# A change to a kernel

A Trainium2 kernel in Tile for eight cores. Each change is traced through the code before it is run; then its result is given, and at the end why.

## The inputs

From the reference program:

~~~python
D_MODEL = 2048
BATCH = 1
SEQ = 1024
DEPTH = 1
DEC_BATCH = 1
DEC_SEQ = 256
PAST_LEN = 128
GRID_W = 64
NA_HEADS = 8
NA_HEAD_DIM = 128
NA_WIDTH = NA_HEADS * NA_HEAD_DIM
NA_WIN_ROWS = 8
NA_WIN_COLS = 16
ML_HEADS = 4
ML_HEAD_DIM = 256
ML_WIDTH = ML_HEADS * ML_HEAD_DIM
ML_CHUNK = 64
ML_CONV_W = 5
MIX_WIDTH = NA_WIDTH + ML_WIDTH
N_GATE_COLS = 2 * 2 * ML_HEADS
PROJ_COLS = 4 * NA_WIDTH + 5 * ML_WIDTH + N_GATE_COLS
RMS_EPS = 1e-6
kernel_name = 'hymba_na2d_mlstm_bidir_encoder'
_drawn_inputs = setup_float32
def setup_float32(seed: int = 0) -> dict:
    key = jax.random.key(0)
    ks = jax.random.split(key, 12)
    nrm = jax.random.normal
    x_prompt = nrm(ks[0], (BATCH, SEQ, D_MODEL), jnp.float32)
    x_sample = nrm(ks[1], (DEC_BATCH, DEC_SEQ, D_MODEL), jnp.float32)
    ln_w = 1.0 + 0.02 * nrm(ks[2], (DEPTH, D_MODEL), jnp.float32)
    w_in = nrm(ks[3], (DEPTH, D_MODEL, PROJ_COLS), jnp.float32) * (D_MODEL ** -0.5)
    na_rpb = 0.1 * nrm(ks[4], (DEPTH, NA_HEADS, 2 * NA_WIN_ROWS - 1, 2 * NA_WIN_COLS - 1), jnp.float32)
    ml_conv_w = nrm(ks[5], (DEPTH, ML_CONV_W, 2 * ML_WIDTH), jnp.float32) * (ML_CONV_W ** -0.5)
    ml_conv_b = 0.02 * nrm(ks[6], (DEPTH, 2 * ML_WIDTH), jnp.float32)
    ig_b = 0.1 * nrm(ks[7], (DEPTH, 2, 1, ML_HEADS), jnp.float32)
    fg_b = jnp.linspace(3.0, 6.0, ML_HEADS, dtype=jnp.float32)[None, None, None, :] + 0.1 * nrm(ks[8], (DEPTH, 2, 1, ML_HEADS), jnp.float32)
    ml_gate_b = jnp.concatenate([ig_b, fg_b], axis=2)
    ml_norm_w = 1.0 + 0.02 * nrm(ks[9], (DEPTH, ML_WIDTH), jnp.float32)
    w_out = nrm(ks[10], (DEPTH, MIX_WIDTH, D_MODEL), jnp.float32) * (MIX_WIDTH ** -0.5)
    final_norm_w = 1.0 + 0.02 * nrm(ks[11], (D_MODEL,), jnp.float32)
    return {'x_prompt': x_prompt, 'x_sample': x_sample, 'ln_w': ln_w, 'w_in': w_in, 'na_rpb': na_rpb,
            'ml_conv_w': ml_conv_w, 'ml_conv_b': ml_conv_b, 'ml_gate_b': ml_gate_b, 'ml_norm_w': ml_norm_w,
            'w_out': w_out, 'final_norm_w': final_norm_w}
def setup_float32(seed=0):
    import zlib
    import numpy as np
    out = dict(_drawn_inputs(seed))
    spreads = {}
    factors = {'ln_w': 6.038, 'na_rpb': 7.48, 'ml_conv_b': 8.0, 'ml_norm_w': 8.0, 'final_norm_w': 2.903}
    for name, (base, spread) in spreads.items():
        noise = np.random.default_rng([zlib.crc32(name.encode()), seed]).standard_normal(out[name].shape)
        drawn = base * np.exp(spread * noise) if base else spread * noise
        out[name] = __import__('jax').numpy.asarray(drawn.astype(out[name].dtype))
    for name, factor in factors.items():
        out[name] = (out[name] * factor).astype(out[name].dtype)
    return out
def setup_inputs():
    return {k: jnp.asarray(v).astype(jnp.bfloat16) for k, v in setup_float32(0).items()}
~~~

## The kernel

This version passes the check below. Parts that the changes do not touch are left out, as marked.

~~~python
import math
import concourse.tile as tile
import concourse.bass as bass
from concourse import mybir
from concourse.masks import make_identity
from concourse.libnrt import PhysicalAddress, get_dma_mask_from_physical, logical_to_physical_core_id
from concourse.kernels.custom_comms.operand import DstId, remote_transfer
A = mybir.AluOpType
F = mybir.ActivationFunctionType
AX = mybir.AxisListType
bf = mybir.dt.bfloat16
f32 = mybir.dt.float32
G8 = [list(range(8))]
LN64 = math.log(64.0)
NEG = -1.0e30
TT = 1280
NCH = [(0, 512), (512, 512), (1024, 256)]
POOL = mybir.EngineType.Pool
def engines(src, dst, taken, count):
    free = get_dma_mask_from_physical(src, dst) & ~taken
    mine = [e for e in range(16) if free >> e & 1][:count]
    assert len(mine) == count
    return sum(1 << e for e in mine)
def input_shard_spec():
    return {
        "na_rpb": (None, ("core_a", "core_b", "hbm"), None, None),
        "ml_gate_b": (None, None, None, ("core_a", "core_b")),
        "ml_norm_w": (None, ("core_a", "core_b", "hbm")),
    }
def kernel(tc, ins, outs):
# ... lines 31 to 33 left out
    V, S, P, Q, T = nc.vector, nc.scalar, nc.gpsimd, nc.sync, nc.tensor
# ... lines 35 to 39 left out
    d_rs = nc.dram_tensor("d_rs", [TT], f32)
    d_g2 = nc.dram_tensor("d_g2", [2, TT], f32)
    d_rpb = nc.dram_tensor("d_rpb", [15, 128], bf)
    with tc.sbuf_pool(name="sb", bufs=1) as sb, tc.psum_pool(name="pj", bufs=8) as pj, \
            tc.manual_schedule(engines={mybir.EngineType.PE, mybir.EngineType.SP}):
        def tl(shape, dt, name, tag=None, bufs=None):
            kw = {}
            if tag is not None:
                kw["tag"] = tag
            if bufs is not None:
                kw["bufs"] = bufs
            return sb.tile(shape, dt, name=name, **kw)
        def ps_tile(name):
            return pj.tile([128, 512], f32, name=name, tag="pj")
        def tp_tile(name):
            return pj.tile([128, 512], f32, name=name, tag="pj")[:].bitcast(bf)
# ... lines 56 to 62 left out
        with nc.allow_non_contiguous_dma(reason="small"):
            S.dma_start(out=lnb[:], in_=ins["ln_w"][0].rearrange("(k p) -> p k", p=128))
        V.tensor_copy(out=lnw[:], in_=lnb[:])
# ... lines 66 to 82 left out
        with nc.allow_non_contiguous_dma(reason="gate columns"):
            Q.dma_start(out=w3a[:, :, 256:272], in_=w_in[:, :, 9216:9232])
        Q.dma_start(out=w3a[:, :, 0:128], in_=w_in[:, :, bass.ds(pid * 128 + 2048, 128)])
        idb = tl([128, 128], bf, "idb")
# ... lines 87 to 100 left out
        P.tensor_tensor(out=ss[:], in0=ss[:], in1=nhalf[:, 0:2], op=A.pow)
# ... lines 102 to 111 left out
        with nc.allow_non_contiguous_dma(reason="small"):
# ... lines 113 to 118 left out
        cw = tl([128, 2, 6], f32, "cw")
        V.tensor_copy(out=cw[:], in_=cwb[:])
        mnw = tl([128, 1], f32, "mnw")
        V.tensor_copy(out=mnw[:], in_=mnb[:])
        rsb = tl([128, TT], f32, "rsb")
        rs = tl([128, 10], f32, "rs")
        with nc.allow_non_contiguous_dma(reason="small"):
# ... lines 126 to 137 left out
        with nc.allow_non_contiguous_dma(reason="toeplitz"):
# ... lines 139 to 141 left out
        V.tensor_scalar(out=rs2[:], in0=rs[:], scalar1=0.5, scalar2=None, op0=A.mult)
# ... lines 143 to 153 left out
        rawq = rawt[:, 2560:5120].bitcast(f32)
        nq = tl([128, 2, TT], bf, "nq")
        rwn = tl([128, 2, 1286], bf, "rwn", tag="rw", bufs=1)
        P.memset(rwn[:, :, 0:2], 0.0)
        P.memset(rwn[:, :, 1026:1028], 0.0)
        P.memset(rwn[:, :, 1284:1286], 0.0)
        for i in range(2):
            for n, (o, l) in enumerate(NCH):
                po = o + (2 if n < 2 else 4)
                if n == 1:
                    V.tensor_copy(out=raw[:, i, o:o + l], in_=p1[i][n])
                else:
                    S.activation(raw[:, i, o:o + l], p1[i][n], F.Copy)
                V.tensor_tensor(out=rwn[:, i, po:po + l], in0=raw[:, i, o:o + l], in1=rsb[:, o:o + l], op=A.mult)
        for n, (o, l) in enumerate(NCH):
            if n == 1:
                V.tensor_copy(out=rawq[:, o:o + l], in_=p1[2][n])
            else:
                S.activation(rawq[:, o:o + l], p1[2][n], F.Copy)
        vv = tl([128, 10, 258], bf, "vv")
        P.memset(vv[:, :, 256:257], 1.0)
        gt = tl([128, 10, 16], f32, "gt")
        for b in range(10):
            p3 = ps_tile(f"p3_{b}")
            for k in range(16):
                T.matmul(p3[:, 0:272], lhsT=xT[:, k, b * 128:(b + 1) * 128], rhs=w3a[:, k, :], start=(k == 0), stop=(k == 15))
            S.activation(vv[:, b, 0:256], p3[:, 0:256], F.Copy, scale=rs[:, b:b + 1])
            S.activation(gt[:, b, :], p3[:, 256:272], F.Copy, scale=rs[:, b:b + 1])
        w3b = tl([128, 16, 384], bf, "w3b", tag="w1", bufs=1)
        for i, base in enumerate((7168, 8192)):
            Q.dma_start(out=w3b[:, :, i * 128:(i + 1) * 128], in_=w_in[:, :, bass.ds(pid * 128 + base, 128)])
        woa = tl([128, 6, 2048], bf, "woa")
        for k in range(6):
            Q.dma_start(out=woa[:, k, :], in_=w_out[:, k, :])
        acc = tl([128, 2, 1282], f32, "acc", tag="big", bufs=1)
        ag = tl([128, 2, TT], bf, "ag", tag="wt", bufs=1)
        qk = tl([128, 4, TT], bf, "qk", tag="qk", bufs=1)
        def conv(i, after=None):
            S.activation(acc[:, i, :], rwn[:, i, 0:1282], F.Identity, bias=cw[:, i, 5:6], scale=cw[:, i, 0:1])
            for j in range(1, 5):
                one = V.scalar_tensor_tensor(out=acc[:, i, :], in0=rwn[:, i, j:j + 1282], scalar=cw[:, i, j:j + 1], in1=acc[:, i, :],
                                             op0=A.mult, op1=A.add)
                if after is not None and j == 1:
                    tc.add_manual_dep(one.ins, after.ins.name, mybir.DependencyInfo(mybir.DependencyClass.NoSync, mybir.DependencyReason.DATA),
                                      reason="gates first")
            th = tl([128, 1282], f32, f"th{i}", tag="t5", bufs=2)
            S.activation(th[:], acc[:, i, :], F.Tanh, scale=0.5)
            V.scalar_tensor_tensor(out=ag[:, i, 0:1024], in0=th[:, 0:1024], scalar=1.0, in1=acc[:, i, 0:1024], op0=A.add, op1=A.mult)
            V.scalar_tensor_tensor(out=ag[:, i, 1024:1280], in0=th[:, 1026:1282], scalar=1.0, in1=acc[:, i, 1026:1282], op0=A.add, op1=A.mult)
        conv(0)
        V.scalar_tensor_tensor(out=nq[:, 0, :], in0=rawq, scalar=128.0 ** -0.5, in1=rsb[:], op0=A.mult, op1=A.mult)
        def nak(n):
            o, l = NCH[n]
            p2 = ps_tile(f"p2_{n}")
            for k in range(16):
                T.matmul(p2[:, 0:l], lhsT=w2[:, k, 0:128], rhs=xT[:, k, o:o + l], start=(k == 0), stop=(k == 15))
            V.tensor_tensor(out=nq[:, 1, o:o + l], in0=p2[:, 0:l], in1=rsb[:, o:o + l], op=A.mult)
        sgt = tl([128, TT], bf, "sgt")
        def s4(n):
            o, l = NCH[n]
            p4 = ps_tile(f"p4_{n}")
            for k in range(16):
                T.matmul(p4[:, 0:l], lhsT=w2[:, k, 128:256], rhs=xT[:, k, o:o + l], start=(k == 0), stop=(k == 15))
            gx = tl([128, 1282], f32, f"gx{n}", tag="t5", bufs=2)
            V.tensor_tensor(out=gx[:, 0:l], in0=p4[:, 0:l], in1=rsb[:, o:o + l], op=A.mult)
            S.activation(gx[:, 512:512 + l], gx[:, 0:l], F.Tanh, scale=0.5)
            V.scalar_tensor_tensor(out=sgt[:, o:o + l], in0=gx[:, 512:512 + l], scalar=1.0, in1=gx[:, 0:l], op0=A.add, op1=A.mult)
        mb = tl([128, 16, 64], bf, "mb")
        flip = tl([128, 128], bf, "flip", tag="mt", bufs=2)
# ... lines 223 to 225 left out
        for i in range(2):
            pf = ps_tile(f"pf{i}")
            T.matmul(pf[:], lhsT=flip[:], rhs=mr[:, i * 8:(i + 1) * 8, :].rearrange("p s c -> p (s c)"), start=True, stop=True)
            S.activation(mb[:, i * 8:(i + 1) * 8, :].rearrange("p s c -> p (s c)"), pf[:], F.Copy)
# ... lines 230 to 236 left out
        P.tensor_copy(out=mi[:], in_=mb[:, 3:12, :])
        P.memset(mi[0:64, 8:9, :], NEG)
        P.memset(mi[64:128, 0:1, :], NEG)
        oz = tl([128, 10, 128], bf, "oz")
        def ozb(b):
            p5 = ps_tile(f"p5_{b}")
            for k in range(16):
                T.matmul(p5[:, 0:256], lhsT=xT[:, k, b * 128:(b + 1) * 128], rhs=w3b[:, k, 0:256], start=(k == 0), stop=(k == 15))
            tz = tl([128, 1282], f32, f"tz{b}", tag="t5", bufs=2)
            S.activation(tz[:, 0:256], p5[:, 0:256], F.Tanh, scale=rs2[:, b:b + 1])
            V.scalar_tensor_tensor(out=tz[:, 128:256], in0=tz[:, 128:256], scalar=1.0, in1=p5[:, 128:256], op0=A.add, op1=A.mult)
            V.scalar_tensor_tensor(out=oz[:, b, :], in0=tz[:, 0:128], scalar=1.0, in1=tz[:, 128:256], op0=A.add, op1=A.mult)
        callt = tl([128, 5160], bf, "callt", tag="call", bufs=1)
        call = callt[:].rearrange("p (d c r e) -> p d c r e", d=2, c=10, r=2)
        def score(c):
            sl = slice(c * 128, (c + 1) * 128)
            pS = ps_tile(f"pS{c}")
            for r in range(2):
                T.matmul(pS[:, 0:128], lhsT=qkv[:, 1, r, sl], rhs=qkv[:, 0, r, sl], start=(r == 0), stop=(r == 1))
            V.tensor_tensor(out=wt[:, :, sl], in0=pS[:, 0:128].unsqueeze(1).to_broadcast([128, 2, 128]), in1=wt[:, :, sl], op=A.mult)
        orders = [([0, 1, 2, 3, 4, 5, 6, 7], [7, 6, 5, 4, 3, 2, 1, 0]), ([8, 9], [9, 8])]
        steps = [(d, o[st], o[st + 1], st) for seq in orders for st in range(len(seq[0]) - 1) for d, o in enumerate(seq)]
        kws, cfs = {}, {}
        def kwk(i):
            d, c, nx, st = steps[i]
            sl = slice(c * 128, (c + 1) * 128)
            pK = tp_tile(f"pK{i}")
            for r in range(2):
                T.transpose(pK[:, r * 128:(r + 1) * 128], qkv[:, 1, r, sl], idb[:])
            kw = tl([128, 256], bf, f"kw{i}", tag="kw", bufs=4)
            if d == 0:
                V.tensor_scalar(out=kw[:], in0=pK[:, 0:256], scalar1=ka[:, d, c:c + 1], scalar2=None, op0=A.mult)
            else:
                S.activation(kw[:], pK[:, 0:256], F.Copy, scale=ka[:, d, c:c + 1])
            kws[i] = kw
        def upd(i):
            d, c, nx, st = steps[i]
            kw = kws.pop(i)
            pU = ps_tile(f"pU{i}")
            for r in range(2):
                T.matmul(pU[:, r * 129:(r + 1) * 129], lhsT=kw[:, r * 128:(r + 1) * 128], rhs=vv[:, c, 128:257], start=True, stop=True)
            cf = tl([128, 258], f32, f"cf{i}", tag=f"cf{d}", bufs=2)
            if st == 0:
                V.tensor_copy(out=cf[:], in_=pU[:, 0:258])
            else:
                V.scalar_tensor_tensor(out=cf[:], in0=cfs[d][:], scalar=gdec[:, d, c:c + 1], in1=pU[:, 0:258], op0=A.mult, op1=A.add)
            cfs[d] = cf
            S.activation(call[:, d, nx].rearrange("p r e -> p (r e)"), cf[:], F.Copy)
        hsb = tl([128, 10, 128], f32, "hsb", tag="ag", bufs=1)
        hss = tl([128, 10], f32, "hss")
        firsts = [(0, 8), (7, 9)]
        def outc(c):
            sl = slice(c * 128, (c + 1) * 128)
            pN = ps_tile(f"pN{c}")
            for d in range(2):
                o = pN[:, d * 129:(d + 1) * 129]
                inter = c not in firsts[d]
                if inter:
                    for r in range(2):
                        T.matmul(o, lhsT=qs[d][:, r, sl], rhs=call[:, d, c, r, :], start=(r == 0), stop=False)
                T.matmul(o, lhsT=wt[:, d, sl], rhs=vv[:, c, 128:257], start=not inter, stop=True)
            pv = pN[:, 0:258].rearrange("p (d e) -> p d e", d=2)
            dn = tl([128, 2], f32, f"dn{c}", tag="dn", bufs=2)
            S.activation(dn[:], pv[:, :, 128], F.Abs)
            V.tensor_tensor(out=dn[:], in0=dn[:], in1=en[:, :, c], op=A.max)
            V.reciprocal(dn[:], dn[:])
            h0 = tl([128, 128], f32, f"h0{c}", tag="h0", bufs=2)
            S.activation(h0[:], pN[:, 0:128], F.Copy, scale=dn[:, 0:1])
            V.scalar_tensor_tensor(out=hsb[:, c, :], in0=pN[:, 129:257], scalar=dn[:, 1:2], in1=h0[:], op0=A.mult, op1=A.add)
            S.activation(h0[:], hsb[:, c, :], F.Square, accum_out=hss[:, c:c + 1])
        atA = tl([128, 8, 96], bf, "atA")
        atB = tl([128, 8, 64], bf, "atB")
        def na_keys(t):
            if t in (0, 1):
                return 0, 512, 7 - 2 * t
            if t in (6, 7):
                return 512, 512, 15 - 2 * t
            if t < 8:
                return (2 * t - 4) * 64, 576, None
            return 1024, 256, 7 - 2 * (t - 8)
        prs, pts = {}, {}
        def na1(t):
            k0, nk, a = na_keys(t)
            sx = tl([128, 640], f32, f"sx{t}", tag="sx", bufs=2)
            st2 = tl([128, 4], f32, f"st{t}", tag="st", bufs=3)
            halves = [(0, nk)] if nk <= 512 else [(0, 320), (320, 256)]
            for (o, l) in halves:
                pq = ps_tile(f"pq{t}_{o}")
                T.matmul(pq[:, 0:l], lhsT=nq[:, 0, t * 128:(t + 1) * 128], rhs=nq[:, 1, k0 + o:k0 + o + l], start=True, stop=True)
                bias = mi[:, o // 64:(o + l) // 64, :] if a is None else mb[:, a + o // 64:a + (o + l) // 64, :]
                V.tensor_tensor_reduce(out=sx[:, o:o + l], in0=pq[:, 0:l], in1=bias.rearrange("p r c -> p (r c)"), scale=1.0,
                                       scalar=(-3.0e38 if o == 0 else st2[:, 0:1]), op0=A.add, op1=A.max,
                                       accum_out=(st2[:, 0:1] if o == 0 else st2[:, 1:2]))
            V.tensor_scalar(out=st2[:, 2:3], in0=(st2[:, 0:1] if nk <= 512 else st2[:, 1:2]), scalar1=-1.0, scalar2=None, op0=A.mult)
            pr = tl([128, 576], bf, f"pr{t}", tag="pr", bufs=2)
            S.activation(pr[:, 0:nk], sx[:, 0:nk], F.Exp, bias=st2[:, 2:3], accum_out=st2[:, 3:4])
            V.reciprocal(st2[:, 3:4], st2[:, 3:4])
            V.tensor_scalar(out=pr[:, 0:nk], in0=pr[:, 0:nk], scalar1=st2[:, 3:4], scalar2=0.5, op0=A.mult, op1=A.mult)
            prs[t] = pr
        def na2(t):
            k0, nk, a = na_keys(t)
            pr = prs.pop(t)
            nb = (nk + 127) // 128
            ptp = tp_tile(f"ptp{t}")
            pt = tl([128, 5, 128], bf, f"pt{t}", tag="pt", bufs=2)
            for j in range(nb):
                kk = min(128, nk - j * 128)
                T.transpose(ptp[0:kk, j * 128:(j + 1) * 128], pr[:, j * 128:j * 128 + kk], idb[:])
            nf = nk // 128
            S.activation(pt[:, 0:nf, :].rearrange("p j q -> p (j q)"), ptp[:, 0:nf * 128], F.Copy)
            if nb > nf:
                V.tensor_copy(out=pt[0:64, nf, :], in_=ptp[0:64, nf * 128:nb * 128])
            pts[t] = pt
        def na3(t):
            k0, nk, a = na_keys(t)
            pt = pts.pop(t)
            nb = (nk + 127) // 128
            pa = ps_tile(f"pa{t}")
            for j in range(nb):
                kk = min(128, nk - j * 128)
                T.matmul(pa[:, 0:128], lhsT=vv[0:kk, k0 // 128 + j, 0:128], rhs=pt[0:kk, j, :], start=(j == 0), stop=(j == nb - 1))
            sg = sgt[:, t * 128:(t + 1) * 128]
            if t < 4:
                dst, w = atA[:, 2 * t:2 * t + 2, 0:64], 64
            elif t < 8:
                dst, w = atB[:, 2 * t - 8:2 * t - 6, :], 64
            else:
                dst, w = atA[:, 4 * (t - 8):4 * (t - 8) + 4, 64:96], 32
            V.tensor_tensor(out=dst, in0=pa[:, 0:128].rearrange("p (s q) -> p s q", q=w), in1=sg.rearrange("p (s q) -> p s q", q=w), op=A.mult)
        nat = [8, 9, 0, 1, 2, 3, 4, 5, 6, 7]
        oord = [3, 4, 2, 5, 1, 6, 0, 7, 8, 9]
        GX = {}
        def exchange_att():
            gall = tl([128, 2, 1286], bf, "gall", tag="rw", bufs=1)
            gfl = gall[:].rearrange("p a b -> p (a b)")
            GX["gA"] = gfl[:, 0:768].rearrange("p (s f) -> p s f", s=8)
            GX["gB"] = gfl[:, 768:1280].rearrange("p (s f) -> p s f", s=8)
            GX["gM"] = gfl[:, 1280:2560].rearrange("p (s f) -> p s f", s=8)
            for (dst, src) in ((GX["gA"], atA), (GX["gB"], atB)):
                with tc.collective(replica_groups=G8, shared_outs=[dst], sems=1) as cc:
                    (s0,) = cc.sems
                    n = cc.remote_dma_broadcast_einops(dst, src[:], remote_sem=s0, rearrange="R p S f -> S p R f")
                    cc.wait_inc(s0, n, acquire=[dst])
        W = {}
        def load_wob():
            wob = tl([128, 16, TT], bf, "wob", tag="xT", bufs=1)
            W["b"] = wob[:].rearrange("p k t -> p (k t)")
            for k in range(6):
                Q.dma_start(out=W["b"][:, k * 2048:(k + 1) * 2048], in_=w_out[:, 10 + k, :])
        def lhs(kt, h):
            if h == 0:
                return (GX["gA"][:, kt, 0:64] if kt < 8 else GX["gM"][:, kt - 8, 0:64])
            if h == 1:
                return (GX["gB"][:, kt, 0:64] if kt < 8 else GX["gM"][:, kt - 8, 64:128])
            return (GX["gA"][:, kt, 64:96] if kt < 8 else GX["gM"][:, kt - 8, 128:160])
        def wcol(kt, o, l):
            if kt < 6:
                return woa[:, kt, o:o + l]
            if kt < 8:
                return woc[:, (kt - 6) * 2048 + o:(kt - 6) * 2048 + o + l]
            if kt < 10:
                return wodv[:, (kt - 8) * 2048 + o:(kt - 8) * 2048 + o + l]
            return W["b"][:, (kt - 10) * 2048 + o:(kt - 10) * 2048 + o + l]
        pOs = {}
        def proj(h, kts):
            nn = 1 if h == 2 else 2
            w = 32 if h == 2 else 64
            nj = 128 // w
            if h not in pOs:
                pOs[h] = [ps_tile(f"pO{h}_{i}") for i in range(nn)]
            for kt in kts:
                for i in range(nn):
                    for j in range(nj):
                        T.matmul(pOs[h][i][j * w:(j + 1) * w, :], lhsT=lhs(kt, h), rhs=wcol(kt, j * nn * 512 + i * 512, 512),
                                 start=(kt == 0), stop=(kt == 15))
        nak(0)
        with hp():
            gtv = gt[:].rearrange("p b (j m) -> p j m b", m=4)
            gbf = tl([128, 4], f32, "gbf")
            S.activation(gbf[:], gbb[:], F.Copy)
            ngb = tl([128, 4], f32, "ngb")
            S.activation(ngb[:], gbb[:], F.Copy, scale=-1.0)
            ab = tl([128, 2, 10], f32, "ab")
            rl = tl([128, 2, 10], f32, "rl")
            for d in range(2):
                S.activation(ab[:, d, :].unsqueeze(1), gtv[:, 2 * d + 1, bass.ds(pida // 2, 1), :], F.Abs, bias=gbf[:, 2 * d + 1:2 * d + 2])
                S.activation(rl[:, d, :].unsqueeze(1), gtv[:, 2 * d + 1, bass.ds(pida // 2, 1), :], F.Relu, bias=ngb[:, 2 * d + 1:2 * d + 2], scale=-1.0)
            S.activation(ab[:], ab[:], F.Exp, scale=-1.0)
            S.activation(ab[:], ab[:], F.Ln, bias=1.0)
            tri = tl([128, 3, 128], f32, "tri", tag="tri", bufs=1)
            P.memset(tri[:], -1.0)
            P.affine_select(out=tri[:, 0, :], in_=tri[:, 0, :], pattern=[[1, 128]], compare_op=A.is_ge, fill=0.0, base=0, channel_multiplier=-1)
            P.affine_select(out=tri[:, 1, :], in_=tri[:, 1, :], pattern=[[-1, 128]], compare_op=A.is_ge, fill=0.0, base=0, channel_multiplier=1)
            pg = ps_tile("pg")
            for d in range(2):
                for i, x in enumerate((rl, ab)):
# ... lines 433 to 441 left out
            tot = fa[:, 1]
            V.tensor_tensor_scan(out=pre[:, 0, 1:8], data0=tot[:, 0, 0:7], data1=zr[:].to_broadcast([128, 7]), initial=0.0, op0=A.add, op1=A.add)
            V.tensor_tensor_scan(out=pre[:, 1, 0:7][:, ::-1], data0=tot[:, 1, 1:8][:, ::-1], data1=zr[:].to_broadcast([128, 7]), initial=0.0,
                                 op0=A.add, op1=A.add)
            V.tensor_copy(out=pre[:, 0, 9:10], in_=tot[:, 0, 8:9])
            V.tensor_copy(out=pre[:, 1, 8:9], in_=tot[:, 1, 9:10])
            fc = tl([128, 2, 10], f32, "fc")
            V.tensor_tensor(out=fc[:], in0=fa[:, 0], in1=pre[:], op=A.add)
            ut = tl([128, 2, 32], f32, "ut")
            P.memset(ut[:], 0.0)
            for d in range(2):
                V.scalar_tensor_tensor(out=ut[:, d, 0:10].unsqueeze(1), in0=gtv[:, 2 * d, bass.ds(pidv // 2, 1), :], scalar=gbf[:, 2 * d:2 * d + 1],
                                       in1=fc[:, d, :].unsqueeze(1), op0=A.add, op1=A.subtract)
            u = ut[:, :, 0:10]
        nak(1)
        with hp():
            pu = ps_tile("pu")
            T.transpose(pu[0:64, 0:128], ut[:].rearrange("p d b -> p (d b)"), idf[:])
            mx = tl([64, 128], f32, "mx")
            P.memset(mx[:], 0.0)
            V.tensor_tensor_scan(out=mx[0:10, :], data0=pu[0:10, 0:128], data1=zr[0:10, :].to_broadcast([10, 128]), initial=0.0, op0=A.max, op1=A.max)
            V.tensor_tensor_scan(out=mx[32:42, :][:, ::-1], data0=pu[32:42, 0:128][:, ::-1], data1=zr[32:42, :].to_broadcast([10, 128]), initial=0.0,
                                 op0=A.max, op1=A.max)
        nak(2)
        with hp():
            bcol = tl([64, 1], f32, "bcol")
            V.tensor_copy(out=bcol[0:32, :], in_=mx[0:32, 127:128])
            V.tensor_copy(out=bcol[32:64, :], in_=mx[32:64, 0:1])
            pb = ps_tile("pb")
            T.transpose(pb[0:1, 0:64], bcol[:], idf[0:64, 0:64])
            crow = tl([1, 64], f32, "crow")
            P.memset(crow[:], 0.0)
            V.tensor_tensor_scan(out=crow[:, 1:8], data0=pb[0:1, 0:7], data1=zr[0:1, :].to_broadcast([1, 7]), initial=0.0, op0=A.max, op1=A.max)
            V.tensor_tensor_scan(out=crow[:, 32:39][:, ::-1], data0=pb[0:1, 33:40][:, ::-1], data1=zr[0:1, :].to_broadcast([1, 7]), initial=0.0,
                                 op0=A.max, op1=A.max)
            V.tensor_copy(out=crow[:, 9:10], in_=pb[0:1, 8:9])
            V.tensor_copy(out=crow[:, 40:41], in_=pb[0:1, 41:42])
        na1(8)
        na1(9)
        s4(2)
        with hp():
            pc = ps_tile("pc")
            T.transpose(pc[0:64, 0:1], crow[:], idf[0:1, 0:1])
            ccol_ = tl([64, 1], f32, "ccol_")
            V.tensor_copy(out=ccol_[:], in_=pc[0:64, 0:1])
            last_gate = V.tensor_scalar(out=mx[:], in0=mx[:], scalar1=ccol_[:, 0:1], scalar2=-1.0, op0=A.max, op1=A.mult)
            for d in range(2):
                Q.dma_start(out=d_g2[d].rearrange("(b t) -> b t", t=128), in_=mx[32 * d:32 * d + 10, :])
            nm = tl([128, 2, TT], f32, "nm", tag="big", bufs=1)
            Q.dma_start(out=nm[:], in_=d_g2[:].partition_broadcast(128))
        with tc.collective(replica_groups=G8, shared_outs=[qk[:]], sems=3) as cc:
            passed = cc.remote_sem_update_broadcast(cc.sems[2]).ins
            for i in range(2):
                if i == 1:
                    conv(1, last_gate)
                for arm in tc.SwitchCoreId([POOL], n=128):
                    me = arm.pa.phys
                    taken, moves = 0, []
                    for to in (me & ~1, me | 1):
                        mask = engines(me, to, taken, 8)
                        taken |= mask
                        pa = PhysicalAddress.from_phys(to)
                        moves.append(remote_transfer(dst_ids=[DstId(rid=pa.rid, pnc=pa.pnc)], dma_engine_mask=mask, remote_sem=cc.sems[i].sem,
                                                     src=ag[:, i, :], dst=qk[:, 2 * (arm.logical % 2) + i, :]))
                    cc.remote_dma_fused(moves)
                cc.wait_inc(cc.sems[i], 16, acquire=[qk[:, i:4:2, :]])
            cc.wait_inc(cc.sems[2], passed.remote_sem_inc(), acquire=[qk[:]])
        woc = tl([128, 4352], bf, "woc", tag="w3", bufs=1)
        for k in range(2):
            Q.dma_start(out=woc[:, k * 2048:(k + 1) * 2048], in_=w_out[:, 6 + k, :])
        na1(0)
        s4(0)
        na2(8)
        na2(9)
        na3(8)
        pum = ps_tile("pum")
        T.transpose(pum[:, 0:64], mx[:], idf[0:64, 0:64])
        na1(1)
        s4(1)
        wod = tl([128, 16, 256], bf, "wod", tag="w2", bufs=1)
        wodv = wod[:].rearrange("p a b -> p (a b)")
        for k in range(2):
            Q.dma_start(out=wodv[:, k * 2048:(k + 1) * 2048], in_=w_out[:, 8 + k, :])
        na2(0)
        na3(9)
        ozb(0)
        na1(2)
        na2(1)
        na3(0)
        nmv = nm[:].rearrange("p d (b t) -> p d b t", t=128)
        en = tl([128, 2, 10], f32, "en")
        V.tensor_tensor(out=en[:], in0=pum[:, 0:64].rearrange("p (d b) -> p d b", d=2)[:, :, 0:10], in1=fc[:], op=A.subtract)
        S.activation(en[:], en[:], F.Exp)
        rr = tl([128, 2, 10], f32, "rr")
        rn = tl([128, 2, 10], f32, "rn")
        P.memset(rr[:], 0.0)
        V.tensor_copy(out=rn[:, 0, :], in_=nmv[:, 0, :, 127])
        V.tensor_copy(out=rn[:, 1, :], in_=nmv[:, 1, :, 0])
        V.tensor_copy(out=rr[:, 0, 1:8], in_=rn[:, 0, 0:7])
        V.tensor_copy(out=rr[:, 0, 9:10], in_=rn[:, 0, 8:9])
        V.tensor_copy(out=rr[:, 1, 0:7], in_=rn[:, 1, 1:8])
        V.tensor_copy(out=rr[:, 1, 8:9], in_=rn[:, 1, 9:10])
        gdec = tl([128, 2, 10], f32, "gdec")
        V.tensor_tensor(out=gdec[:], in0=rn[:], in1=rr[:], op=A.subtract)
        S.activation(gdec[:], gdec[:], F.Exp)
        ka = tl([128, 2, 10], f32, "ka")
        V.tensor_tensor(out=ka[:], in0=u, in1=rn[:], op=A.add)
        S.activation(ka[:], ka[:], F.Exp)
        rb = tl([128, 2, 10], f32, "rb")
        V.tensor_scalar(out=rb[:], in0=rr[:], scalar1=-1.0, scalar2=-LN64, op0=A.mult, op1=A.add)
        ub = tl([128, 2, 10], f32, "ub")
        V.tensor_scalar(out=ub[:], in0=u, scalar1=-LN64, scalar2=None, op0=A.add)
        qs = [tl([128, 2, TT], bf, f"qs{d}", tag=f"qs{d}", bufs=1) for d in range(2)]
        qkv = qk[:].rearrange("p (r a) t -> p a r t", a=2)
        wt = tl([128, 2, TT], bf, "wt", tag="wt", bufs=1)
        e = tl([128, 2, 1286], bf, "e", tag="rw", bufs=1)
        for d in range(2):
            sg = 1 if d == 0 else -1
            ex = tl([128, 1282], f32, f"ex{d}", tag="t5", bufs=2)
            V.tensor_tensor(out=ex[:, 0:TT].rearrange("p (b t) -> p b t", t=128), in0=nmv[:, d],
                            in1=rb[:, d, :].unsqueeze(2).to_broadcast([128, 10, 128]), op=A.add)
            S.activation(e[:, d, 0:TT], ex[:, 0:TT], F.Exp)
            V.tensor_tensor(out=nmv[:, d], in0=nmv[:, d], in1=ub[:, d, :].unsqueeze(2).to_broadcast([128, 10, 128]), op=A.add)
            P.affine_select(out=nmv[:, d], in_=nmv[:, d], pattern=[[0, 10], [sg, 128]], compare_op=A.is_ge, fill=NEG, base=0,
                            channel_multiplier=-sg)
            S.activation(wt[:, d, :], nm[:, d, :], F.Exp)
            V.tensor_tensor(out=qs[d][:], in0=qkv[:, 0], in1=e[:, d, 0:TT].unsqueeze(1).to_broadcast([128, 2, TT]), op=A.mult)
        nat = [3, 4, 5, 6, 7]
        for i in range(12):
            if i < 9:
                ozb(i + 1)
            if i < 5:
                na1(nat[i])
            if i < 6:
                na2(2 if i == 0 else nat[i - 1])
            if i < 7:
                na3(i + 1)
            if 2 <= i < 7:
                score(2 * i - 4)
                score(2 * i - 3)
            if 2 <= i < 10:
                kwk(2 * i - 4)
                kwk(2 * i - 3)
            if 3 <= i < 11:
                upd(2 * i - 6)
                upd(2 * i - 5)
            if i == 7:
                exchange_att()
            if i == 10:
                load_wob()
            if 7 <= i < 12:
                outc(oord[2 * (i - 7)])
                outc(oord[2 * (i - 7) + 1])
        xy = tl([128, 4 * TT], bf, "xy", tag="qk", bufs=1)
        xr, yn = xy[:, 0:2560], xy[:, 2560:5120]
        fw = tl([128, 2 * TT], bf, "fw", tag="wt", bufs=1)
        fnw = ins["final_norm_w"]
        for j in range(2):
            for h in range(2):
                Q.dma_start(out=xr[j * 64:(j + 1) * 64, h * 1024:(h + 1) * 1024], in_=xp[0, bass.ds(pid * 64 + h * 512, 64), j * 1024:(j + 1) * 1024])
            Q.dma_start(out=fw[j * 64:(j + 1) * 64, 0:1024], in_=fnw[j * 1024:(j + 1) * 1024].partition_broadcast(64))
        for j in range(4):
# ... lines 604 to 612 left out
        hr = tl([128, 10], f32, "hr")
        V.tensor_reduce(out=hr[:], in_=hg[:, bass.ds((pidv // 2) * 2, 2), :].rearrange("p r b -> p b r"), axis=AX.X, op=A.add)
        V.tensor_scalar(out=hr[:], in0=hr[:], scalar1=1.0 / 256, scalar2=1e-6, op0=A.mult, op1=A.add)
        P.tensor_tensor(out=hr[:], in0=hr[:], in1=nhalf[:, 0:10], op=A.pow)
        V.scalar_tensor_tensor(out=hr[:], in0=hr[:], scalar=0.25, in1=rs[:], op0=A.mult, op1=A.mult)
        memb = tl([128, 2564], f32, "memb", tag="big", bufs=1)
        mem = memb[:, 0:640].bitcast(bf).rearrange("p (s f) -> p s f", s=8)
        for b in range(10):
            mt = tl([128, 128], bf, f"mt{b}", tag="mt", bufs=2)
            V.scalar_tensor_tensor(out=mt[:], in0=hsb[:, b, :], scalar=hr[:, b:b + 1], in1=oz[:, b, :], op0=A.mult, op1=A.mult)
            pm = tp_tile(f"pm{b}")
            T.transpose(pm[:, 0:128], mt[:], idb[:])
            if b < 4:
                dst, w = mem[:, 2 * b:2 * b + 2, 0:64], 64
            elif b < 8:
                dst, w = mem[:, 2 * b - 8:2 * b - 6, 64:128], 64
            else:
                dst, w = mem[:, 4 * (b - 8):4 * (b - 8) + 4, 128:160], 32
            S.activation(dst, pm[:, 0:128].rearrange("p (s q) -> p s q", q=w), F.Copy, scale=mnw[:, 0:1])
# ... lines 632 to 638 left out
        V.tensor_tensor(out=selx[:, 0, 0:64], in0=idf[:, 0:64], in1=idf[:, 64:128], op=A.add)
        V.tensor_copy(out=selx[:, 0, 64:128], in_=selx[:, 0, 0:64])
        V.tensor_tensor(out=selx[:, 1, 0:32], in0=selx[:, 0, 0:32], in1=selx[:, 0, 32:64], op=A.add)
# ... lines 642 to 644 left out
        WID = {0: 64, 1: 64, 2: 32}
        sys_ = {}
        def resid(h):
            nn = 1 if h == 2 else 2
            yo = h * 1024
            pO = pOs[h]
            sy = tl([128, 4], f32, f"sy{h}", tag="sy", bufs=3)
            sys_[h] = sy
            for i in range(nn):
                a = yo + i * 512
                V.tensor_tensor(out=y[:, a:a + 512], in0=pO[i][:], in1=xr[:, a:a + 512], op=A.add)
                S.activation(ysq[:, i * 512:i * 512 + 512], y[:, a:a + 512], F.Square, accum_out=sy[:, i:i + 1])
        def finish(h):
            nn = 1 if h == 2 else 2
            w = WID[h]
# ... lines 660 to 662 left out
            sy = sys_[h]
            pr2 = ps_tile(f"pr2{h}")
            for i in range(nn):
                T.matmul(pr2[:, 0:1], lhsT=(sel4 if h == 2 else sel2), rhs=sy[:, i:i + 1], start=(i == 0), stop=(i == nn - 1))
            V.tensor_scalar(out=sy[:, 2:3], in0=pr2[:, 0:1], scalar1=1.0 / 2048, scalar2=1e-6, op0=A.mult, op1=A.add)
            P.tensor_tensor(out=sy[:, 3:4], in0=sy[:, 2:3], in1=nhalf[:, 0:1], op=A.pow)
            for i in range(nn):
                a = yo + i * 512
                fo = 1024 if h == 2 else i * 512
                V.scalar_tensor_tensor(out=yn[:, a:a + 512], in0=y[:, a:a + 512], scalar=sy[:, 3:4], in1=fw[:, fo:fo + 512], op0=A.mult, op1=A.mult)
            for (p, c, l, go, hh) in pieces:
                if hh != h:
# ... lines 675 to 683 left out
                for j in range(nj):
                    c0 = j * width + c - yo
                    if h == 2:
                        dst = outs[1][0, :, c0:c0 + l].rearrange("(R t) f -> t R f", t=32)
                    else:
                        dst = outs[0][0, h * 512:(h + 1) * 512, c0:c0 + l].rearrange("(R t) f -> t R f", t=64)
                    Q.dma_start(out=dst, in_=go[j * w:(j + 1) * w, :, :])
        def g512(t):
            return t.rearrange("p (r f) -> p r f", r=8)
        woaf = woa[:].rearrange("p k c -> p (k c)")
        pieces = [
            (0, 0, 512, g512(woaf[:, 0:4096]), 0),
            (1, 512, 512, g512(woaf[:, 4096:8192]), 0),
            (2, 2048, 512, g512(woaf[:, 8192:12288]), 2),
            (3, 1024, 512, g512(woc[:, 0:4096]), 1),
            (4, 1536, 256, g512(qs[0][:].rearrange("p r t -> p (r t)")[:, 0:2048]), 1),
            (5, 1792, 256, g512(qs[1][:].rearrange("p r t -> p (r t)")[:, 0:2048]), 1),
        ]
        with tc.collective(replica_groups=G8, shared_outs=[go for (_, _, _, go, _) in pieces], sems=6) as cg:
            proj(0, range(8, 16))
            resid(0)
            proj(2, range(8, 16))
            resid(2)
            proj(1, range(8, 12))
            finish(0)
            proj(1, range(12, 16))
# ... lines 710 to 713 left out
~~~

## The check

Each version is built for the chip and then run in the instruction-level simulator with its race detector on. The run must end, and the outputs must be finite and agree with the reference within bounds. A version can fail by a data race, a semaphore race, a deadlock, NaN or inf, wrong values, a read of memory that it has not written, or a refusal by the build. The simulator fills memory that was never written with NaN and refuses most reads of bytes that still belong to an earlier tile. Tile gives a tile its slot at its first write; tiles of one tag take their slots in the order in which the code first writes them, while other ready work may be reordered; a deadlock over slots is found when the kernel is built. The race detector takes semaphore waits and drains, with what follows from them, as order. Queue order serves between TensorE's matmuls and transposes, except in the row-tile case below; on another engine it does not order a compute instruction's write after an earlier compute instruction's read, whatever the distance. It also counts as data races, when nothing orders them, two engines on one PSUM bank and 32-partition quadrant, reads included; two matmuls from different row tiles of one tiling mode into one bank and quadrant; and two Pool instructions in which different Q7 cores both read or both write the same 16 partitions, the cores being counted from each operand's start partition. A wait on an engine's compute instruction covers its earlier compute instructions. Most reads of SBUF or PSUM bytes last written under another tensor's name are refused, padding included.

## Change 1, to the kernel above

~~~diff
--- before.py
+++ after.py
@@ -185,22 +185,31 @@
         woa = tl([128, 6, 2048], bf, "woa")
         for k in range(6):
             Q.dma_start(out=woa[:, k, :], in_=w_out[:, k, :])
-        acc = tl([128, 2, 1282], f32, "acc", tag="big", bufs=1)
         ag = tl([128, 2, TT], bf, "ag", tag="wt", bufs=1)
         qk = tl([128, 4, TT], bf, "qk", tag="qk", bufs=1)
-        def conv(i, after=None):
-            S.activation(acc[:, i, :], rwn[:, i, 0:1282], F.Identity, bias=cw[:, i, 5:6], scale=cw[:, i, 0:1])
+        def silu2(i, acc):
+            th = tl([128, 1282], f32, f"th{i}", tag="t5", bufs=2)
+            S.activation(th[:], acc[:], F.Tanh, scale=0.5)
+            V.scalar_tensor_tensor(out=ag[:, i, 0:1024], in0=th[:, 0:1024], scalar=1.0, in1=acc[:, 0:1024], op0=A.add, op1=A.mult)
+            V.scalar_tensor_tensor(out=ag[:, i, 1024:1280], in0=th[:, 1026:1282], scalar=1.0, in1=acc[:, 1026:1282], op0=A.add, op1=A.mult)
+        def conv_q():
+            acc = tl([128, 1282], f32, "acc0", tag="qs0", bufs=1)
+            S.activation(acc[:], rwn[:, 0, 0:1282], F.Identity, bias=cw[:, 0, 5:6], scale=cw[:, 0, 0:1])
             for j in range(1, 5):
-                one = V.scalar_tensor_tensor(out=acc[:, i, :], in0=rwn[:, i, j:j + 1282], scalar=cw[:, i, j:j + 1], in1=acc[:, i, :],
-                                             op0=A.mult, op1=A.add)
-                if after is not None and j == 1:
-                    tc.add_manual_dep(one.ins, after.ins.name, mybir.DependencyInfo(mybir.DependencyClass.NoSync, mybir.DependencyReason.DATA),
-                                      reason="gates first")
-            th = tl([128, 1282], f32, f"th{i}", tag="t5", bufs=2)
-            S.activation(th[:], acc[:, i, :], F.Tanh, scale=0.5)
-            V.scalar_tensor_tensor(out=ag[:, i, 0:1024], in0=th[:, 0:1024], scalar=1.0, in1=acc[:, i, 0:1024], op0=A.add, op1=A.mult)
-            V.scalar_tensor_tensor(out=ag[:, i, 1024:1280], in0=th[:, 1026:1282], scalar=1.0, in1=acc[:, i, 1026:1282], op0=A.add, op1=A.mult)
-        conv(0)
+                V.scalar_tensor_tensor(out=acc[:], in0=rwn[:, 0, j:j + 1282], scalar=cw[:, 0, j:j + 1], in1=acc[:], op0=A.mult, op1=A.add)
+            silu2(0, acc)
+        def conv_k():
+            dg = tl([128, 5, 128], bf, "dg", tag="sx", bufs=2)
+            for j in range(5):
+                V.tensor_scalar(out=dg[:, j, :], in0=idb[:], scalar1=cw[:, 1, j:j + 1], scalar2=None, op0=A.mult)
+            acc = tl([128, 1282], f32, "acc1", tag="qs1", bufs=1)
+            for (o, l) in ((0, 428), (428, 428), (856, 426)):
+                pcv = ps_tile(f"pcv{o}")
+                for j in range(5):
+                    T.matmul(pcv[:, 0:l], lhsT=dg[:, j, :], rhs=rwn[:, 1, o + j:o + j + l], start=(j == 0), stop=(j == 4))
+                S.activation(acc[:, o:o + l], pcv[:, 0:l], F.Identity, bias=cw[:, 1, 5:6])
+            silu2(1, acc)
+        conv_q()
         V.scalar_tensor_tensor(out=nq[:, 0, :], in0=rawq, scalar=128.0 ** -0.5, in1=rsb[:], op0=A.mult, op1=A.mult)
         def nak(n):
             o, l = NCH[n]
@@ -300,7 +309,7 @@
             S.activation(dn[:], pv[:, :, 128], F.Abs)
             V.tensor_tensor(out=dn[:], in0=dn[:], in1=en[:, :, c], op=A.max)
             V.reciprocal(dn[:], dn[:])
-            h0 = tl([128, 128], f32, f"h0{c}", tag="h0", bufs=2)
+            h0 = tl([128, 128], f32, f"h0{c}", tag="sx", bufs=2)
             S.activation(h0[:], pN[:, 0:128], F.Copy, scale=dn[:, 0:1])
             V.scalar_tensor_tensor(out=hsb[:, c, :], in0=pN[:, 129:257], scalar=dn[:, 1:2], in1=h0[:], op0=A.mult, op1=A.add)
             S.activation(h0[:], hsb[:, c, :], F.Square, accum_out=hss[:, c:c + 1])
@@ -328,7 +337,7 @@
                                        scalar=(-3.0e38 if o == 0 else st2[:, 0:1]), op0=A.add, op1=A.max,
                                        accum_out=(st2[:, 0:1] if o == 0 else st2[:, 1:2]))
             V.tensor_scalar(out=st2[:, 2:3], in0=(st2[:, 0:1] if nk <= 512 else st2[:, 1:2]), scalar1=-1.0, scalar2=None, op0=A.mult)
-            pr = tl([128, 576], bf, f"pr{t}", tag="pr", bufs=2)
+            pr = tl([128, 576], bf, f"pr{t}", tag="pr", bufs=3)
             S.activation(pr[:, 0:nk], sx[:, 0:nk], F.Exp, bias=st2[:, 2:3], accum_out=st2[:, 3:4])
             V.reciprocal(st2[:, 3:4], st2[:, 3:4])
             V.tensor_scalar(out=pr[:, 0:nk], in0=pr[:, 0:nk], scalar1=st2[:, 3:4], scalar2=0.5, op0=A.mult, op1=A.mult)
@@ -410,6 +419,7 @@
                         T.matmul(pOs[h][i][j * w:(j + 1) * w, :], lhsT=lhs(kt, h), rhs=wcol(kt, j * nn * 512 + i * 512, 512),
                                  start=(kt == 0), stop=(kt == 15))
         nak(0)
+        nak(1)
         with hp():
             gtv = gt[:].rearrange("p b (j m) -> p j m b", m=4)
             gbf = tl([128, 4], f32, "gbf")
@@ -453,7 +463,8 @@
                 V.scalar_tensor_tensor(out=ut[:, d, 0:10].unsqueeze(1), in0=gtv[:, 2 * d, bass.ds(pidv // 2, 1), :], scalar=gbf[:, 2 * d:2 * d + 1],
                                        in1=fc[:, d, :].unsqueeze(1), op0=A.add, op1=A.subtract)
             u = ut[:, :, 0:10]
-        nak(1)
+        nak(2)
+        s4(2)
         with hp():
             pu = ps_tile("pu")
             T.transpose(pu[0:64, 0:128], ut[:].rearrange("p d b -> p (d b)"), idf[:])
@@ -462,7 +473,10 @@
             V.tensor_tensor_scan(out=mx[0:10, :], data0=pu[0:10, 0:128], data1=zr[0:10, :].to_broadcast([10, 128]), initial=0.0, op0=A.max, op1=A.max)
             V.tensor_tensor_scan(out=mx[32:42, :][:, ::-1], data0=pu[32:42, 0:128][:, ::-1], data1=zr[32:42, :].to_broadcast([10, 128]), initial=0.0,
                                  op0=A.max, op1=A.max)
-        nak(2)
+        conv_k()
+        na1(8)
+        na1(9)
+        s4(0)
         with hp():
             bcol = tl([64, 1], f32, "bcol")
             V.tensor_copy(out=bcol[0:32, :], in_=mx[0:32, 127:128])
@@ -476,15 +490,15 @@
                                  op0=A.max, op1=A.max)
             V.tensor_copy(out=crow[:, 9:10], in_=pb[0:1, 8:9])
             V.tensor_copy(out=crow[:, 40:41], in_=pb[0:1, 41:42])
-        na1(8)
-        na1(9)
-        s4(2)
+        na1(0)
+        na2(8)
+        ozb(0)
         with hp():
             pc = ps_tile("pc")
             T.transpose(pc[0:64, 0:1], crow[:], idf[0:1, 0:1])
             ccol_ = tl([64, 1], f32, "ccol_")
             V.tensor_copy(out=ccol_[:], in_=pc[0:64, 0:1])
-            last_gate = V.tensor_scalar(out=mx[:], in0=mx[:], scalar1=ccol_[:, 0:1], scalar2=-1.0, op0=A.max, op1=A.mult)
+            V.tensor_scalar(out=mx[:], in0=mx[:], scalar1=ccol_[:, 0:1], scalar2=-1.0, op0=A.max, op1=A.mult)
             for d in range(2):
                 Q.dma_start(out=d_g2[d].rearrange("(b t) -> b t", t=128), in_=mx[32 * d:32 * d + 10, :])
             nm = tl([128, 2, TT], f32, "nm", tag="big", bufs=1)
@@ -492,8 +506,6 @@
         with tc.collective(replica_groups=G8, shared_outs=[qk[:]], sems=3) as cc:
             passed = cc.remote_sem_update_broadcast(cc.sems[2]).ins
             for i in range(2):
-                if i == 1:
-                    conv(1, last_gate)
                 for arm in tc.SwitchCoreId([POOL], n=128):
                     me = arm.pa.phys
                     taken, moves = 0, []
@@ -509,23 +521,21 @@
         woc = tl([128, 4352], bf, "woc", tag="w3", bufs=1)
         for k in range(2):
             Q.dma_start(out=woc[:, k * 2048:(k + 1) * 2048], in_=w_out[:, 6 + k, :])
-        na1(0)
-        s4(0)
-        na2(8)
+        na1(1)
         na2(9)
         na3(8)
+        s4(1)
         pum = ps_tile("pum")
         T.transpose(pum[:, 0:64], mx[:], idf[0:64, 0:64])
-        na1(1)
-        s4(1)
         wod = tl([128, 16, 256], bf, "wod", tag="w2", bufs=1)
         wodv = wod[:].rearrange("p a b -> p (a b)")
         for k in range(2):
             Q.dma_start(out=wodv[:, k * 2048:(k + 1) * 2048], in_=w_out[:, 8 + k, :])
+        na1(2)
         na2(0)
         na3(9)
-        ozb(0)
-        na1(2)
+        ozb(1)
+        na1(3)
         na2(1)
         na3(0)
         nmv = nm[:].rearrange("p d (b t) -> p d b t", t=128)
@@ -551,7 +561,8 @@
         V.tensor_scalar(out=rb[:], in0=rr[:], scalar1=-1.0, scalar2=-LN64, op0=A.mult, op1=A.add)
         ub = tl([128, 2, 10], f32, "ub")
         V.tensor_scalar(out=ub[:], in0=u, scalar1=-LN64, scalar2=None, op0=A.add)
-        qs = [tl([128, 2, TT], bf, f"qs{d}", tag=f"qs{d}", bufs=1) for d in range(2)]
+        qst = [tl([128, 2, 1282], bf, f"qs{d}", tag=f"qs{d}", bufs=1) for d in range(2)]
+        qs = [q[:, :, 0:TT] for q in qst]
         qkv = qk[:].rearrange("p (r a) t -> p a r t", a=2)
         wt = tl([128, 2, TT], bf, "wt", tag="wt", bufs=1)
         e = tl([128, 2, 1286], bf, "e", tag="rw", bufs=1)
@@ -561,37 +572,36 @@
             V.tensor_tensor(out=ex[:, 0:TT].rearrange("p (b t) -> p b t", t=128), in0=nmv[:, d],
                             in1=rb[:, d, :].unsqueeze(2).to_broadcast([128, 10, 128]), op=A.add)
             S.activation(e[:, d, 0:TT], ex[:, 0:TT], F.Exp)
-            V.tensor_tensor(out=nmv[:, d], in0=nmv[:, d], in1=ub[:, d, :].unsqueeze(2).to_broadcast([128, 10, 128]), op=A.add)
+            P.tensor_tensor(out=nmv[:, d], in0=nmv[:, d], in1=ub[:, d, :].unsqueeze(2).to_broadcast([128, 10, 128]), op=A.add)
             P.affine_select(out=nmv[:, d], in_=nmv[:, d], pattern=[[0, 10], [sg, 128]], compare_op=A.is_ge, fill=NEG, base=0,
                             channel_multiplier=-sg)
             S.activation(wt[:, d, :], nm[:, d, :], F.Exp)
-            V.tensor_tensor(out=qs[d][:], in0=qkv[:, 0], in1=e[:, d, 0:TT].unsqueeze(1).to_broadcast([128, 2, TT]), op=A.mult)
-        nat = [3, 4, 5, 6, 7]
-        for i in range(12):
-            if i < 9:
-                ozb(i + 1)
-            if i < 5:
-                na1(nat[i])
+            V.tensor_tensor(out=qs[d], in0=qkv[:, 0], in1=e[:, d, 0:TT].unsqueeze(1).to_broadcast([128, 2, TT]), op=A.mult)
+        for i in range(11):
+            if i < 8:
+                ozb(i + 2)
+            if i < 4:
+                na1(i + 4)
             if i < 6:
-                na2(2 if i == 0 else nat[i - 1])
+                na2(i + 2)
             if i < 7:
                 na3(i + 1)
-            if 2 <= i < 7:
-                score(2 * i - 4)
-                score(2 * i - 3)
+            if i < 5:
+                score(2 * i)
+                score(2 * i + 1)
+            if 1 <= i < 9:
+                kwk(2 * i - 2)
+                kwk(2 * i - 1)
             if 2 <= i < 10:
-                kwk(2 * i - 4)
-                kwk(2 * i - 3)
-            if 3 <= i < 11:
-                upd(2 * i - 6)
-                upd(2 * i - 5)
+                upd(2 * i - 4)
+                upd(2 * i - 3)
             if i == 7:
                 exchange_att()
-            if i == 10:
+            if i == 8:
                 load_wob()
-            if 7 <= i < 12:
-                outc(oord[2 * (i - 7)])
-                outc(oord[2 * (i - 7) + 1])
+            if 6 <= i < 11:
+                outc(oord[2 * (i - 6)])
+                outc(oord[2 * (i - 6) + 1])
         xy = tl([128, 4 * TT], bf, "xy", tag="qk", bufs=1)
         xr, yn = xy[:, 0:2560], xy[:, 2560:5120]
         fw = tl([128, 2 * TT], bf, "fw", tag="wt", bufs=1)
@@ -690,14 +700,16 @@
                     Q.dma_start(out=dst, in_=go[j * w:(j + 1) * w, :, :])
         def g512(t):
             return t.rearrange("p (r f) -> p r f", r=8)
+        def qh(d):
+            return g512(qst[d][:].rearrange("p r t -> p (r t)")[:, 0:2048])
         woaf = woa[:].rearrange("p k c -> p (k c)")
         pieces = [
             (0, 0, 512, g512(woaf[:, 0:4096]), 0),
             (1, 512, 512, g512(woaf[:, 4096:8192]), 0),
             (2, 2048, 512, g512(woaf[:, 8192:12288]), 2),
             (3, 1024, 512, g512(woc[:, 0:4096]), 1),
-            (4, 1536, 256, g512(qs[0][:].rearrange("p r t -> p (r t)")[:, 0:2048]), 1),
-            (5, 1792, 256, g512(qs[1][:].rearrange("p r t -> p (r t)")[:, 0:2048]), 1),
+            (4, 1536, 256, qh(0), 1),
+            (5, 1792, 256, qh(1), 1),
         ]
         with tc.collective(replica_groups=G8, shared_outs=[go for (_, _, _, go, _) in pieces], sems=6) as cg:
             proj(0, range(8, 16))
~~~

### Trace

1. Hunks, in order.
- Conv: `acc` leaves tag `big`. `conv_q` keeps the vector taps, with `acc0` in tag `qs0`. `conv_k` builds `dg` (tag `sx`), multiplies on TensorE into three `pcv` tiles (tag `pj`), and puts `acc1` in tag `qs1`. The silu half becomes `silu2`.
- `h0` moves to tag `sx`; `pr` gets three slots.
- Call order: `nak(1)`, `nak(2)`, `s4(2)`, `conv_k`, `na1(8)`, `na1(9)`, `s4(0)`, `na1(0)`, `na2(8)`, `ozb(0)` move earlier. `last_gate` and the conv inside the collective go away.
- After the collective: `na1(1)`, `na2(9)`, `na3(8)`, `s4(1)`, `pum`, `wod` and so on.
- `qst` tiles of [128,2,1282], with `qs` as views of them.
- The `ub` addition moves from VectorE to Pool.
- The main loop has 11 trips with shifted indices; `load_wob` runs at i=8.
- `qh(d)` replaces the flat views of `qs`.

2. Are the values from `conv_k` right? `T.matmul(pcv[:, 0:l], lhsT=dg[:, j, :], rhs=rwn[:, 1, o + j:o + j + l], ...)` computes dg.T @ rwn, and `dg` is diagonal, so partition p gets cw[p,1,j]·rwn[p,1,o+j+n]. This is the old tap sum. The bias cw[:,1,5] comes in at the ACTIVATE. Is bf16 for `dg` a loss? The inputs are bf16 and `cw` is a copy of `cwb`; the fill of `cwb` is left out, but at worst a weight is rounded once to bf16. `start=(j == 0)` opens a group alone in its bank, and l=428 is at most 512 fp32, one bank, as the Trainium skill's PSUM page requires.

3. Range and written bytes. The last piece has o=856, l=426, j=4: columns 860 to 1286, exactly the width of `rwn`. Columns 0:2, 1026:1028 and 1284:1286 are memset; 2:1026 and 1028:1284 come from the raw loop. `acc1` pieces cover 0:428, 428:856 and 856:1282, and `silu2` reads 0:1282. All five slices of `dg` are written before use. No gap.

4. Operands. `dg` and `rwn` are both bf16 in SBUF; ScalarE reads PSUM and writes fp32 SBUF. `tensor_scalar` takes `idb` with an fp32 [128,1] scalar. Legal.

5. Tag `big`: with `acc` gone, `nm` and later `memb` remain (2564·4 = 10256 bytes), so the slot keeps its size. `acc0` and `acc1` take 1282·4 = 5128 bytes and `qst` 2·1282·2 = 5128. Growth: 16 bytes for qs, 1152 for `pr`, minus 1024 for `h0`; about 144 plus padding. The total cannot be formed.

6. Can tag `sx` (two slots) lock? First writes: `dg`, sx8, sx9, sx0, sx1, sx2, sx3, then 4 to 7, then `h0`. sx9 needs `dg` free: its last readers are `pcv` matmuls, ahead of `na1(8)` on the PE queue. sx0 needs sx8's Exp, which needs a `pr` slot; pr8, pr9 and pr0 have three. The first `h0` is in trip 6, after `na1(7)` in trip 3, so the old tiles drain first. No cycle.

7. Tag `pr`: live 8, 9, 0; pr1 needs `na2(8)`, which PE issues before `na1(1)`. pr2 needs `na2(9)`, before `na1(2)`. pr3 needs `na2(0)`, before `na1(3)`. Trip 0: pr4 needs `na2(1)`, already issued. Trip 3: pr7 needs `na2(4)`, from trip 2. Closed.

8. Tag `pt` (two): pt8, pt9; pt0 needs `na3(8)`, earlier; pt1 needs `na3(9)`; pt2 in trip 0 needs `na3(0)`; pt7 in trip 5 needs `na3(5)`, from trip 4. Closed.

9. Tag `t5` (two): th0, gx2, th1, gx0, tz0, gx1, tz1, ex0, ex1, tz2. th1 waits for th0's vector reads, which depend only on `rwn`. tz2 waits for ex0, which needs `nm` and `rb`, from gate work ahead on PE; ex0 is freed by the Exp into `e`. `e` needs `rwn` free, whose last reader is now a `conv_k` matmul, far ahead. The chain to tz2 does not pass through anything PE issues later.

10. Do reordered reads have their data? `na1(8)` and `na1(9)` use keys 1024:1280, from `nak(2)`, before. `na1(2)` uses 0:576, from `nak(0)` and `nak(1)`. `na3(8)` needs `s4(2)`, `na3(0)` `s4(0)`, `na3(4)` `s4(1)`; all called earlier. `w2` is last read by `s4(1)`, which now stands before the `wod` load. `ozb(0)` needs `w3b`, loaded above, and `rs2`.

11. The collective: is anything left unsent? `src=ag[:, i, :]` is written by `silu2(0, ...)` and `silu2(1, ...)`, both traced before it. The `SwitchCoreId` arms, `cc.sems[i]`, the wait of 16 and `passed` are unaltered. The removed manual edge was only `NoSync` ordering. `score(0)` in trip 0 now makes PE stand until `qk` arrives; senders need `ag`, whose PE producers lie earlier on every core. No cross-core cycle.

12. The loop. `kwk` in trip i=1 makes 0,1; trip 2 makes 2,3 and then `upd` takes 0,1: four live, as many as `bufs=4`. There are 16 steps; trip 8 makes 14,15 and trip 9 consumes them. `outc` in trip 6 takes 3,4, needing steps 4 to 7; `upd` did 6,7 in trip 5. Trip 8: chunks 1,6 need steps 10,11, done in trip 7. Trip 10: chunks 8,9 need 14,15, from trip 9. `score` covers 0 to 9 in trips 0 to 4. `ozb` covers 2 to 9, `na1` 4 to 7, `na2` 2 to 7, `na3` 1 to 7.

13. `load_wob` at i=8 reuses tag `xT`; the last reader is `ozb(9)` in trip 7. `exchange_att` at i=7 follows `na3(7)` in trip 6, so `atA` and `atB` are complete.

14. `P.tensor_tensor(out=nmv[:, d], ...)`: all operands are SBUF, starting at partition 0, and `affine_select` on the same engine also starts at 0, so each Q7 core stays on its 16 partitions. The GPSIMD page's warning concerns partitions that another core wrote; none here. The write follows VectorE's reads for `ex` and `rn`, tracked accesses of the same tile across engines.

15. `qst` columns 1280:1282 are never written locally. Who reads them? `qs` matmul reads stay below 1280. `qh` spans flat 0:2048, which includes 1280 and 1281. It is listed in `shared_outs`; `Q.dma_start(out=dst, in_=go[...])` reads it. Eight ranks of 256 columns fill all 2048 if the send has the same form as before; that send is partly left out in `finish`. The view has the same shape and 4096 contiguous bytes per partition, and on every core the same offset, so on a core that receives all eight pieces the received writes replace every byte before the read.

16. Weighing: no fault was found. The riskiest new access is `qh`'s pass over the two unwritten columns, closed by `go` being a received output of 8·256 columns on a core that receives all eight pieces. Next is slot sharing in `sx`, closed by PE order `conv_k()` before `na1(8)`. The remaining doubt is the unseen space total and the hidden part of `finish`. The forecast is a pass.

Verdict before the run: it passes the check (chance of passing: 86 in 100).

### Result

The version read memory that it had not written, or went out of bounds.

~~~text
concourse.bass_interp.WorkerFailure: Worker process crashed during simulation: 2 (exit code 1), 3 (exit code 1), 4 (exit code 1), 6 (exit code 1), 7 (exit code 1), 8 (exit code 1)
Worker 2 raised RuntimeError: Attempt to read data for sbuf tensor qs0_1317 (id: 105) accessed memory that's potentially conflicting with
- acc0_614 (line 51, id: 39)
(The other workers' errors are in this exception's `raised`, and on stderr.)
~~~

## Trying a fix

Step 15 met the bytes: columns 1280:1282 of `qst`'s first row lie inside `qh`'s flat 0:2048 and no local write covers them. `acc0_614` wrote bytes 2560 to 2564 of that slot; `qs0_1317` never wrote them itself. What fails is its closing of the read by the received pieces, taken for every core. The message gives no columns. `qs1` has the same hole.

~~~diff
--- before.py
+++ after.py
@@ -562,6 +562,6 @@
         ub = tl([128, 2, 10], f32, "ub")
         V.tensor_scalar(out=ub[:], in0=u, scalar1=-LN64, scalar2=None, op0=A.add)
-        qst = [tl([128, 2, 1282], bf, f"qs{d}", tag=f"qs{d}", bufs=1) for d in range(2)]
-        qs = [q[:, :, 0:TT] for q in qst]
+        qst = [tl([128, 2564], bf, f"qs{d}", tag=f"qs{d}", bufs=1) for d in range(2)]
+        qs = [q[:, 0:2 * TT].rearrange("p (r t) -> p r t", r=2) for q in qst]
         qkv = qk[:].rearrange("p (r a) t -> p a r t", a=2)
         wt = tl([128, 2, TT], bf, "wt", tag="wt", bufs=1)
@@ -702,5 +702,5 @@
             return t.rearrange("p (r f) -> p r f", r=8)
         def qh(d):
-            return g512(qst[d][:].rearrange("p r t -> p (r t)")[:, 0:2048])
+            return g512(qst[d][:, 0:2048])
         woaf = woa[:].rearrange("p k c -> p (k c)")
         pieces = [
~~~

The multiplication into `qs[d]` now writes flat columns 0:2560 without a gap, so every byte that `qh` reads was written under its own tile's name. The four spare columns, 2560:2564, lie at the end, where nothing reads; `woc` keeps such an unread tail already. The tile stays at 5128 bytes, so the space total does not change. What remains is a wrong value or a race that the crash hid. Chance of passing: 90 in 100.

The patched version passed the check.

The pass bears out that the hole inside `qh` set off the refusal. The patched version was not run on a chip. The patch only quiets the check: the same values go to the same flat output range, and only the inner layout of `qs` moves, with no added instruction or wait. It gives up nothing of the change. The hunks were run together, so neither is proven alone, and the `qs1` half was not tested separately.

## Why change 1 failed

The deciding rule is the check's: most reads of SBUF or PSUM bytes last written under another tensor's name are refused, padding included, and this one was. In the left-out lines of `finish` every core sends its pieces to the rank 0 core alone, so on the cores that refused no peer's write into `go` reached the bytes. Before the change `out=qs[d][:]` filled the whole tile.

In the patched version columns 1280 and 1281 hold local `qs` values and open rank 5's 256-column slot (5·256 = 1280). Had those lasted on the rank 0 core, its output columns there would be wrong, yet the output agreed with the reference within bounds. So peers' data very likely lands there on the rank 0 core; the other cores receive nothing into `go`, and their store reads what the tile held. The send itself is in the left-out lines of `finish`.

The trace in hindsight. Step 15's closing argument shows that the bytes are fresh only on a core that receives the pieces. It does not show that this core's record gives them to `qs0`, and the check refuses by the name of the last writer. The assumption that every core that reads `go` also receives the pieces was never tested.

The printed code held the warning. Before the change `qs` was [128,2,TT], filled entirely by `out=qs[d][:]`, and no earlier tile used its tags. `woa` and `woc[:, 0:4096]` are likewise filled by local DMAs before they serve as `go`. Among the pieces, only the two `qh` views span locally unwritten bytes, over a former tile. `gall` also lies over former tiles and is filled by peers, and its reads passed, but `remote_dma_broadcast_einops` fills it on every core, so it is a different case. Step 16 then ranked this access riskiest and closed it by the same argument.

Step 10's "now" is idle: `s4(1)` preceded the `wod` load before too.

To carry over. When a tile that is partly written locally is padded to share a tag with an earlier tile, check that every flat view that is read across the pad is written under the new tile's name, locally or by a peer, on every core that reads it; here the pieces go to the rank 0 core alone, while every core reads the view.
